# A change to a kernel

A Trainium2 kernel in raw Bass. Each change is traced through the code before it is run; then its result is given, and at the end why.

## The inputs

From the reference program:

~~~python
D_MODEL = 2048
BATCH = 1
SEQ = 256
DEPTH = 1
CHUNK = 64
D_MIX = D_MODEL
NORM_EPS = 1e-6
DSA_WIDTH = D_MIX // 2
DSA_HEAD_DIM = 128
DSA_HEADS = DSA_WIDTH // DSA_HEAD_DIM
IDX_HEADS = 16
IDX_DIM = 64
TOPK_MAX = 256
ROPE_THETA = 10000.0
RWKV_WIDTH = D_MIX - DSA_WIDTH
RWKV_HEAD_DIM = 64
RWKV_HEADS = RWKV_WIDTH // RWKV_HEAD_DIM
DECAY_LORA = 64
AICL_LORA = 64
GATE_LORA = 160
GN_EPS = 64e-5
N_GROUPS = 4
EXPERTS_PER_GROUP = 4
N_EXPERTS = N_GROUPS * EXPERTS_PER_GROUP
TOP_K_IN_GROUP = 2
D_EXPERT = 512
DSA_SPLITS = (DSA_WIDTH, DSA_WIDTH, DSA_WIDTH, IDX_HEADS * IDX_DIM, IDX_DIM, IDX_HEADS)
RWKV_SPLITS = (RWKV_WIDTH, DECAY_LORA, RWKV_WIDTH, RWKV_WIDTH, AICL_LORA, GATE_LORA)
DSA_COLS = sum(DSA_SPLITS)
RWKV_COLS = sum(RWKV_SPLITS)
IN_COLS = DSA_COLS + RWKV_COLS
A_HEADS = 8
A_EXPAND = 128
A_HEAD_V = 128
A_WIDTH = A_HEADS * A_EXPAND
A_CHUNK = 16
B_GROUPS = ((128, 1), (512, 4), (2048, 16))
B_HEADS_PER_GROUP = 4
B_HEAD_DIM = 64
C_WIDTH = 768
def setup_inputs(seed=0):
    out = dict(first_inputs(seed))
    for name, value in second_inputs(seed + 1).items():
        if name != "x":
            out[name + "_2"] = value
    return out
def setup_inputs(seed=0):
    import zlib
    import numpy as np
    out = dict(_drawn_inputs(seed))
    spreads = {}
    factors = {'q_gain': 7.277,
     'k_gain': 8.0,
     'k_k': 22.336,
     'k_a': 3.0,
     'ln_x_w': 6.824,
     'ln_x_b': 26.91,
     'b_route_group': 8.0,
     'b_route_expert': 29.315,
     'rel_bias_2': 49.662,
     'mix_norm_pre_2': 5.194,
     'mix_norm_post_2': 86.251,
     'b_gate_2': 37.926,
     'hgrn_norm_w_2': 53.989,
     'conv_b_2': 64.0,
     'conv_ln_g_2': 200.0,
     'conv_ln_b_2': 200.0,
     'mlp_norm_pre_2': 21.656,
     'mlp_norm_post_2': 88.651,
     'g_ffn': 4.797}
    for name, (base, spread) in spreads.items():
        noise = np.random.default_rng([zlib.crc32(name.encode()), seed]).standard_normal(out[name].shape)
        drawn = base * np.exp(spread * noise) if base else spread * noise
        out[name] = __import__('jax').numpy.asarray(drawn.astype(out[name].dtype))
    for name, factor in factors.items():
        out[name] = (out[name] * factor).astype(out[name].dtype)
    return out
~~~

## The kernel

This version passes the check below. Parts that the changes do not touch are left out, as marked.

~~~python
from contextlib import ExitStack
import numpy as np
import concourse.bass as bass
from concourse import mybir
F32 = mybir.dt.float32
F32R = mybir.dt.float32r
U32 = mybir.dt.uint32
ALU = mybir.AluOpType
ACT = mybir.ActivationFunctionType
AX = mybir.AxisListType
P = 128
D = 2048
S = 256
T = S // P
KT = D // P
RING = 8
FEW = 4
KC = 4
# ... lines 19 to 21 left out
IH, ID = 16, 64
AW = NH * HD
RH, RN = 16, 64
TOPK = 64
QCH = 64
LW, LA, LG = 64, 64, 160
DSA_COLS = 3 * AW + IH * ID + ID + IH
RW_COLS = 3 * AW + LW + LA + LG
IN1 = DSA_COLS + RW_COLS
W1 = IN1 // 24
NG, EPG = 4, 4
NE = NG * EPG
FE = 512
SLICES = 16
GH, GK = 8, 128
GW = GH * GK
BH, BD = 12, 64
# ... lines 39 to 66 left out
        block = u // (2 * h) == w // (2 * h)
# ... lines 68 to 77 left out
    half = width // 2
    inv = np.float32(10000.0) ** (-np.arange(half, dtype=np.float32) * np.float32(2.0 / width))
    ang = (np.arange(S, dtype=np.float32)[:, None] * inv[None, :]).astype(np.float32)
    both = np.stack([np.cos(ang.astype(np.float64)), np.sin(ang.astype(np.float64))])
# ... lines 82 to 97 left out
COL = {}
# ... lines 99 to 103 left out
MAIN = COL["rw_ident"][0]
RW0, HG0, RT0 = COL["rw_ident"][0], COL["hg_diag"][0], COL["rt_ahead"][0]
def over(ap, axis, n):
    a = ap.unsqueeze(axis)
    shape = list(a.shape)
    shape[axis] = n
    return a.broadcast_to(shape)
class Steps:
    def __init__(self, engine, sem):
        self.engine, self.sem, self.n = engine, sem, 0
    def __call__(self, ins):
        self.n += 1
        ins.then_inc(self.sem, 1)
        self.engine.wait_ge(self.sem, self.n)
        return ins
class Ring:
    def __init__(self, nc, sem, buf):
        self.buf = buf
        self.full = [sem(f"slot{i}_full") for i in range(RING)]
        self.free = [sem(f"slot{i}_free") for i in range(RING)]
        self.loads, self.uses = [0] * RING, [0] * RING
    def packed(self, cols, slots):
        flat = self.buf[:].rearrange("p s k n -> p (s k n)")
        return flat[:, 0:slots * KC * cols].rearrange("p (s k n) -> p s k n", s=slots, n=cols)
    def load(self, sp, slot, src, k, cols=NB, view=None):
        sp.wait_ge(self.free[slot], k)
        dst = (self.buf if view is None else view)[:, slot, :, 0:cols]
        sp.dma_start(dst, src).then_inc(self.full[slot], 16)
    def first(self, sp, src, slots=RING, begin=0, view=None):
        for j in range(begin, slots):
            ap = src(0, j)
            self.load(sp, j, ap, self.loads[j] + 1, ap.shape[-1], view)
            self.loads[j] += 1
    def rest(self, sp, src, iters, body, slots=RING, beside=lambda i, j: None):
# ... lines 138 to 149 left out
    def done(self, engine, j, i, body, slots=RING):
        engine.wait_ge(self.free[j % slots], i * (body // slots) + (self.uses[j % slots] + j // slots + 2))
# ... lines 152 to 154 left out
class Split:
    HALF = KC // 2
    def __init__(self, stage, ring, act, body, ready=None, slots=RING, width=NB, view=None, align=512):
        self.view = ring.buf if view is None else view
        self.ring, self.act, self.body, self.nc = ring, act, body, stage.chip.nc
        self.ready, self.slots = ready is not None, slots
        self.w = [stage.sb(f"w_{n}", [P, 4, self.HALF, width], F32R, align) for n in ("hi", "lo")]
        self.a = ready if self.ready else [stage.sb(f"a_{n}", [P, KT, S], F32R, align) for n in ("hi", "lo")]
        self.hi_done, self.lo_done, self.half_used, self.act_hi, self.act_lo = (
            stage.sem(n) for n in ("hi_done", "lo_done", "half_used", "act_hi", "act_lo"))
# ... lines 165 to 167 left out
    def begin_scalar(self, sc, cols=lambda j: NB):
        for q in range(4):
            ks = slice(q * KC, (q + 1) * KC)
            self.nc.scalar.copy(self.a[0][:, ks], self.act[:, ks]).then_inc(self.act_hi, 1)
            if q < 2:
                self.hi(sc, q, 0, cols(q))
    def begin_vector(self, ve, cols=lambda j: NB):
        for q in range(4):
            ks = slice(q * KC, (q + 1) * KC)
            ve.wait_ge(self.act_hi, q + 1)
            self.nc.vector.tensor_tensor(self.a[1][:, ks], self.act[:, ks], self.a[0][:, ks].bitcast(F32),
                                         ALU.subtract).then_inc(self.act_lo, 1)
            if q < 2:
                self.lo(ve, q, 0, cols(q))
    def begin_tensor(self, pe):
        pe.sem_inc(self.half_used, 2)
    def part_hi(self, q):
        ks = slice(q * KC, (q + 1) * KC)
        self.nc.scalar.copy(self.a[0][:, ks], self.act[:, ks]).then_inc(self.act_hi, 1)
    def part_lo(self, ve, q):
        ks = slice(q * KC, (q + 1) * KC)
        ve.wait_ge(self.act_hi, q + 1)
        self.nc.vector.tensor_tensor(self.a[1][:, ks], self.act[:, ks], self.a[0][:, ks].bitcast(F32),
                                     ALU.subtract).then_inc(self.act_lo, 1)
    def chunks(self, make, engine, i, first, last, cols=lambda j: NB):
# ... lines 193 to 198 left out
    def done(self, engine, j, i=0):
# ... lines 200 to 202 left out
    def hi_half(self, sc, j, half, i, cols=NB):
        ring, slot = self.ring, j % self.slots
# ... lines 205 to 210 left out
        self.nc.scalar.copy(self.w[0][:, self._half(j, half), :, 0:cols],
                            self.view[:, slot, ks, 0:cols]).then_inc(self.hi_done, 1)
    def hi(self, sc, j, i, cols=NB):
        for half in range(2):
            self.hi_half(sc, j, half, i, cols)
    def lo_half(self, ve, j, half, i, cols=NB):
        ve.wait_ge(self.hi_done, self._halves(j, half, i))
        ks, q = slice(half * self.HALF, (half + 1) * self.HALF), self._half(j, half)
        self.nc.vector.tensor_tensor(self.w[1][:, q, :, 0:cols], self.view[:, j % self.slots, ks, 0:cols],
                                     self.w[0][:, q, :, 0:cols].bitcast(F32), ALU.subtract).then_inc(self.lo_done, 1)
    def lo(self, ve, j, i, cols=NB):
        for half in range(2):
            self.lo_half(ve, j, half, i, cols)
    def use_half(self, pe, j, half, out, parts, k0, first, last, cols=NB, tiles=T, i=0):
# ... lines 225 to 234 left out
        mm.then_inc(self.half_used if half == 0 else self.ring.free[j % self.slots], 1)
    def use(self, pe, j, i, out, parts, k0, first, last, cols=NB, tiles=T):
        if not self.ready:
            pe.wait_ge(self.act_lo, k0 // KC + 1)
        for half in range(2):
# ... lines 240 to 246 left out
def inverse_root(nc, step, x, y, tmp, asked, rooted):
    step.engine.sem_inc(asked, 1)
    step.engine.wait_ge(rooted, 1)
    step(nc.vector.reciprocal(y, y))
    step(nc.vector.tensor_tensor(tmp, y, y, ALU.mult))
    step(nc.vector.tensor_tensor(tmp, tmp, x, ALU.mult))
    step(nc.vector.tensor_scalar(tmp, tmp, -0.5, 1.5, ALU.mult, ALU.add))
    step(nc.vector.tensor_tensor(y, y, tmp, ALU.mult))
def root(nc, x, y, asked, rooted):
    nc.scalar.wait_ge(asked, 1)
    nc.scalar.activation(y, x, ACT.Sqrt).then_inc(rooted, 1)
class Chip:
    def __init__(self, nc, ctx, dram):
        self.nc, self.dram = nc, dram
        self.psum = ctx.enter_context(nc.psum_tensor("psum", [P, 8, 512], F32))
        self.const = ctx.enter_context(nc.sbuf_tensor("const", [P, MAIN], F32))
        self.ring = Ring(nc, lambda n: ctx.enter_context(nc.semaphore(n)),
                         ctx.enter_context(nc.sbuf_tensor("ring", [P, RING, KC, NB], F32)))
        self.cols = ctx.enter_context(nc.sbuf_tensor("cols", [P, P], F32))
        self.warm = ctx.enter_context(nc.sbuf_tensor("warm", [P, 1], F32))
    def c(self, name):
        at, n = COL[name]
        return self.const[:, at:at + n]
    def warm_root(self):
        self.nc.scalar.activation(self.warm[:], self.c("ones")[:, 0:1], ACT.Sqrt)
class Stage:
    def __init__(self, chip, name):
        self.chip, self.name, self.ctx, self.sems = chip, name, ExitStack(), []
    def __enter__(self):
        return self
    def __exit__(self, *error):
        if error[0] is None:
            for sem in self.sems:
                self.chip.nc.gpsimd.sem_clear(sem)
                self.chip.nc.release_semaphore(sem)
        return self.ctx.__exit__(*error)
    def sb(self, name, shape, dt=F32, align=32):
        return self.ctx.enter_context(self.chip.nc.sbuf_tensor(f"{self.name}_{name}", shape, dt, align_bytes=align))
    def sem(self, name):
        self.sems.append(self.chip.nc.alloc_semaphore(f"{self.name}_{name}"))
# ... lines 287 to 292 stand in the diff
               ("conv_b_2", CT), ("conv_ln_g_2", CT), ("conv_ln_b_2", CT), ("hgrn_lb_logits_2", GH)):
# ... lines 294 to 338 stand in the diff
        self.mean, self.rs, self.tmp = (st.sb(f"n_{n}", [P, T]) for n in ("mean", "rs", "tmp"))
        self.dve, self.asked, self.rooted, self.scaled, self.turned, self.left, self.left2 = (
            st.sem(f"n_{n}") for n in ("dve", "asked", "rooted", "scaled", "turned", "left", "left2"))
        self.groups = KT // 2
    def bank(self, g):
        return self.chip.psum[:, 2 + g % 6]
    def root(self):
        root(self.chip.nc, self.mean[:], self.rs[:], self.asked, self.rooted)
    def factors(self, ve):
        nc, step = self.chip.nc, Steps(ve, self.dve)
        step(nc.vector.tensor_reduce(self.mean[:], self.sums, AX.X, ALU.add))
        step(nc.vector.tensor_scalar(self.mean[:], self.mean[:], 1.0 / D, 1e-6, ALU.mult, ALU.add))
        inverse_root(nc, step, self.mean[:], self.rs[:], self.tmp[:], self.asked, self.rooted)
    def scale(self, q):
        at = slice(q * NB, (q + 1) * NB)
        for t in range(T):
            ins = self.chip.nc.vector.tensor_scalar(self.y[:, t, at], self.x[:, t, at], self.rs[:, t:t + 1], None, ALU.mult)
            ins.then_inc(self.scaled, 1)
    def tensor(self, pe):
        nc = self.chip.nc
        for g in range(self.groups):
            pe.wait_ge(self.scaled, T * (g // 2 + 1))
            if g >= 6:
                pe.wait_ge((self.left, self.left2)[g % 2], (g - 6) // 2 + 1)
            turn(nc, pe, self.bank(g), self.chip.c("ident"),
                 [self.y[:, t, k * P:(k + 1) * P] for k in (2 * g, 2 * g + 1) for t in range(T)], self.turned)
    def leave_scalar(self, sc, q):
        g = 2 * q
        sc.wait_ge(self.turned, g + 1)
        for k in (2 * g, 2 * g + 1):
            ins = self.chip.nc.scalar.activation(self.out[:, k], self.bank(g)[:, k % 2 * S:(k % 2 + 1) * S], ACT.Identity,
                                                 scale=self.gain[:, k:k + 1],
# ... lines 371 to 380 left out
    def parts_hi(self, sc, split):
        self.leave_scalar(sc, 0)
        for q in range(KC):
            if q + 1 < KC:
                self.leave_scalar(sc, q + 1)
            sc.wait_ge(self.left, q + 1)
            sc.wait_ge(self.left2, q + 1)
            split.part_hi(q)
    def parts_lo(self, ve, split, first, second):
        self.leave_vector(ve, 0)
        first()
        for q in range(KC):
            if q + 1 < KC:
                self.leave_vector(ve, q + 1)
            split.part_lo(ve, q)
            if q == 0:
                second()
class Modulation:
    def __init__(self, chip, ctx):
        nc = chip.nc
        self.chip, self.used, self.loaded, self.left, self.start = chip, 0, 0, 0, 0
        self.row = ctx.enter_context(nc.sbuf_tensor("ada_row", [P, NB], F32))
        self.copied, self.stored = (ctx.enter_context(nc.semaphore(f"ada_{n}")) for n in ("copied", "stored"))
        at = CC["c_2"][0]
        self.c = lambda k: chip.cols[:, at + k:at + k + 1].broadcast_to([P, 32])
        self.bank = lambda part: chip.psum[:, 7]
# ... lines 407 to 411 left out
    def spares(self, st, tiles, totals, conditioned):
        self.tiles, self.totals, self.conditioned = tiles, totals, conditioned
        self.filled = [st.sem(f"filled{n}") for n in range(3)]
        self.spent, self.summed = st.sem("spent"), st.sem("summed")
# ... lines 416 to 418 left out
        part, half = divmod(group, 2)
# ... lines 420 to 422 left out
    def spare_sync(self, sp):
        w = self.chip.dram["w_ada_2"][0]
        for u in range(self.units):
# ... lines 426 to 430 left out
            sp.dma_start(self.tiles[u % 3], w[k * P:(k + 1) * P, at:at + D // 2]).then_inc(self.filled[u % 3], 16)
    def spare_vector(self, ve):
        nc, at = self.chip.nc, CC["c_2"][0]
        for u in range(self.units):
# ... lines 435 to 437 left out
            if u == 0:
                ve.wait_ge(self.conditioned, 1)
            if k == 0 and group >= 2:
                ve.wait_ge(self.summed, group - 1)
# ... lines 442 to 448 left out
    def spare_tensor(self, pe):
        nc = self.chip.nc
        for group in range(self.units // KT):
            part, half = divmod(group, 2)
            yield self.spare_tick(group * KT + KT - 1) + 4
            if half == 0 and part:
                pe.wait_ge(self.copied, part)
# ... lines 456 to 460 left out
            mm.then_inc(self.summed, 1)
    def spare_scalar(self, sc):
        for part in range(self.SPARE // KT):
            yield self.spare_tick(part * 2 * KT + 2 * KT - 1) + 6
            sc.wait_ge(self.summed, 2 * part + 2)
# ... lines 466 to 469 left out
        ring = self.chip.ring
# ... lines 471 to 473 left out
        ring, n = self.chip.ring, (upto - self.start) // RING
        ring.loads, ring.uses = [x + n - 1 for x in self.loads], [x + n for x in self.uses]
    def load(self, sp, upto):
        for j in range(self.loaded, upto):
            self.chip.ring.load(sp, j % RING, self.source(0, 0), self.loads[j % RING] + (j - self.start) // RING)
            self.loaded += 1
    def use(self, pe, n):
        ring, nc = self.chip.ring, self.chip.nc
        for j in range(self.used, self.used + n):
            part, k = divmod(j, KT)
            if k == 0 and part:
                pe.wait_ge(self.copied, part)
            pe.wait_ge(ring.full[j % RING], 16 * (self.uses[j % RING] + (j - self.start) // RING + 1))
            self.product(pe, j, ring.buf[:, j % RING]).then_inc(ring.free[j % RING], 1)
# ... lines 488 to 509 left out
def rwkv(chip, mixT, x1, vt, bonus, ada):
    nc, d, bank = chip.nc, chip.dram, chip.psum
# ... lines 512 to 519 left out
    half = lambda i: slice(H * i, H * i + H)
    heads = lambda a: a.rearrange("p t (h c) -> p t h c", h=RH)
    with Stage(chip, "rw") as st:
# ... lines 523 to 528 left out
        norm, stat, newton = (st.sb(n, [P, T, RH]) for n in ("norm", "stat", "newton"))
# ... lines 530 to 537 left out
        rows = pool_[:, 7168:7168 + 3 * AW].rearrange("p (j n) -> p j n", j=3)
# ... lines 539 to 541 left out
        tmp = rk = y
# ... lines 543 to 550 left out
        X, Av, v, v_prev, Ga, mu_v = part(0), part(0), part(2), part(3), part(3), flat(state[:])
# ... lines 552 to 554 left out
        slot = lambda a, t, hp, q: a[:, ((t * 2 + hp) * Q + q) * H:((t * 2 + hp) * Q + q + 1) * H]
# ... lines 556 to 567 left out
        at = lambda r0, a, n: d["proj1"][r0:r0 + S, DSA_COLS + a:DSA_COLS + a + n].rearrange("(t p) n -> p t n", p=P)
# ... lines 569 to 768 left out
                        mm = nc.tensor.transpose(bank[0:n, j, t * P:(t + 1) * P], cur[:, t, at_:at_ + n], chip.c("ident"))
# ... lines 770 to 966 left out
    nc, d, ring, bank = chip.nc, chip.dram, chip.ring, chip.psum
# ... lines 968 to 972 left out
    pair = lambda b: slice((b % 2) * T, (b % 2) * T + T)
# ... lines 974 to 977 left out
        split = Split(st, ring, mixT, body, slots=FEW)
        lnr = st.sb("lnr", [P, 2, AW])
        norm, stat, newton = (st.sb(n, [P, T, RH]) for n in ("norm", "stat", "newton"))
        x_in, left, rows_in, dve, centred, squared, asked, rooted, ready, turned, moved = (
            st.sem(n) for n in ("x_in", "left", "rows_in", "dve", "centred", "squared", "asked", "rooted", "ready",
                                "turned", "moved"))
# ... lines 984 to 1098 left out
CAP, AT = (0, P, 86, 64), (0, 0, P, P + 86)
# ... lines 1100 to 1104 left out
    def __init__(self, chip, st):
        self.d = chip.dram
        self.w, self.b = st.sb("w", [P, KT, NG + NE]), st.sb("b", [P, NG + NE])
        self.masks = st.sb("masks", [P, NCONST - RT0])
        self.w_in, self.b_in, self.masks_in = (st.sem(n) for n in ("w_in", "b_in", "masks_in"))
    def load(self, sp):
        w, b, d = self.w, self.b, self.d
        sp.dma_start(w[:, :, 0:NG], d["w_route_group"][0].rearrange("(k p) n -> p k n", p=P)).then_inc(self.w_in, 16)
        sp.dma_start(w[:, :, NG:], d["w_route_expert"][0].rearrange("(k p) n -> p k n", p=P)).then_inc(self.w_in, 16)
        sp.dma_start(b[:, 0:NG], row(d["b_route_group"])).then_inc(self.b_in, 16)
        sp.dma_start(b[:, NG:], row(d["b_route_expert"])).then_inc(self.b_in, 16)
        sp.dma_start(self.masks[:], d["consts"][:, RT0:NCONST]).then_inc(self.masks_in, 16)
def normed_parts(chip, name, x, y, parts, gain, ada, inputs):
    nc, bank = chip.nc, chip.psum
    with Stage(chip, name) as st:
        mean, scale, tmp = st.sb("mean", [P, T]), st.sb("scale", [P, T]), st.sb("tmp", [P, T])
        summed, dve, asked, rooted, scaled, turned, hi_made, lo_made = (
            st.sem(n) for n in ("summed", "dve", "asked", "rooted", "scaled", "turned", "hi_made", "lo_made"))
        groups = KT // 2
        src = lambda k: bank[:, k // 2 % 4, k % 2 * S:(k % 2 + 1) * S]
        with nc.Block() as block:
            @block.sync
            def _(sp):
                inputs.load(sp)
                ada.load(sp, 80)
# ... lines 1130 to 1165 left out
class Routing:
    def __init__(self, ctx, nc):
        sb = lambda n, s, dt=F32, align=32: ctx.enter_context(nc.sbuf_tensor(f"rt_{n}", s, dt, align_bytes=align))
        self.order = sb("order", [P, NG], mybir.dt.int32)
        self.share, self.slot_share = sb("share", [P, T, EPG]), sb("slot_share", [P, NG, EPG])
        self.parts = [sb(f"a_{n}", [P, KT, S], F32R, ALIGN) for n in ("hi", "lo")]
        self.slot_parts = sb("s", [P, KT, T * PITCH], F32R)
# ... lines 1173 to 1176 left out
        at = group[ROUNDS[s][0]] * EPG + ROUNDS[s][1]
# ... lines 1178 to 1180 left out
    nc, d, bank = chip.nc, chip.dram, chip.psum
# ... lines 1182 to 1191 left out
        tmp = st.sb("tmp", [P, T, NG, EPG])
        size, rank, of = st.sb("size", [P, NG]), st.sb("rank", [P, NG]), st.sb("of", [P, NG, NG])
        place, mine, where = st.sb("place", [P, T]), st.sb("mine", [P, T]), st.sb("where", [P, T, NG])
        ahead, orders = st.sb("ahead", [P, T, NG]), st.sb("orders", [P, NG])
# ... lines 1196 to 1211 left out
            def _(sp):
                sp.wait_ge(ordered, 1)
                chip.ring.first(sp, expert_chunk(sp, rt, source))
# ... lines 1215 to 1384 left out
    both = "U0 t U1 d0 U2 d1 U3 d2 d3 U4 u0 U5 u1 U6 u2 U7 u3 u4 T u5 D0 u6 D1 u7 D2 D3"
# ... lines 1386 to 1395 left out
    nc, ring, bank, d = chip.nc, chip.ring, chip.psum, chip.dram
# ... lines 1397 to 1399 left out
    tiles = lambda s: T if rank(s) == 0 else 1
    rows = lambda s: P if rank(s) == 0 else CAP[rank(s)]
    both = lambda s: rank(s) == BOTH
    wide = lambda s: T * rows(s) if both(s) else rows(s)
    half = CAP[BOTH]
# ... lines 1405 to 1411 left out
        split = Split(st, ring, None, body, ready=rt.parts, align=ALIGN)
# ... lines 1413 to 1417 left out
        act_done, he_done, turned, heT_hi, heT_lo, added, placed, returned = (
            st.sem(n) for n in ("act_done", "he_done", "turned", "heT_hi", "heT_lo", "added", "placed", "returned"))
# ... lines 1420 to 1436 left out
            def _(sp):
                chunk = expert_chunk(sp, rt, source)
                sp.wait_ge(ada.stored, 16 * 5)
                sp.dma_start(mod_rows, d["mod"][0:1, 0:5 * D].rearrange("a (r p) -> (a r) p", p=P)).then_inc(mod_in, 16)
                sp.dma_start(mod_bias, d["b_ada_2"][:, 0:5 * D].rearrange("a (r p) -> (a r) p", p=P)).then_inc(mod_in, 16)
                ring.rest(sp, chunk, 1, body)
                ring.first(sp, next_weights, FEW)
# ... lines 1444 to 1644 left out
    nc, ring, bank, d = chip.nc, chip.ring, chip.psum, chip.dram
# ... lines 1646 to 1652 left out
    pair = lambda b: 4 if b % 2 == 0 else 6
    base = lambda e: n_up + e * one
    at = lambda i, e, step, first: i * (per * step) + (e * step + first)
    with Stage(chip, "mlp") as st:
        split = Split(st, ring, act, body, slots=FEW)
        spare = ring.buf[:, FEW:].rearrange("p s k n -> p s (k n)")
        tiles, total = (spare[:, 0], spare[:, 1]), spare[:, 2]
# ... lines 1660 to 1662 left out
        norm = Normed(chip, st, x, out, n_sums[:], act, gain, shift)
        r_ss, r_rs, r_nt = (st.sb(n, [P, T]) for n in ("r_ss", "r_rs", "r_nt"))
        r_dve, r_asked, r_rooted, r_summed, n_summed, cleared = (
            st.sem(n) for n in ("r_dve", "r_asked", "r_rooted", "r_summed", "n_summed", "cleared"))
# ... lines 1667 to 1669 left out
        act_done, he_done, turned, heT_hi, heT_lo, added = (
            st.sem(n) for n in ("act_done", "he_done", "turned", "heT_hi", "heT_lo", "added"))
        weight, squares, warm = st.sb("weight", [P, D]), st.sb("squares", [P, T, D // NB]), st.sb("warm", [P, 1])
        ss, rs, nt = (st.sb(n, [P, T]) for n in ("ss", "rs", "nt"))
        rows_in, dve, squared, asked, rooted, summed, stored = (
            st.sem(n) for n in ("rows_in", "dve", "squared", "asked", "rooted", "summed", "stored"))
# ... lines 1676 to 1723 left out
                def step(i, e):
                    up(i, base(e))
                    down(i, e, base(e) + n_up)
                    pe.wait_ge(added, at(i, e, 4, 4))
                    turn_he(i, e)
# ... lines 1729 to 1765 left out
                def step(i, e):
                    turned_hi(i, e)
                    hi(i, base(e), 2, 6)
                    f(i, e, base(e) + 3)
                    hi(i, base(e), 6, one + 2)
# ... lines 1771 to 1815 left out
                def step(i, e):
                    turned_lo(i, e)
                    lo(i, base(e), 2, n_up + 2)
                    f(i, e)
                    for b in range(4):
                        lo(i, base(e), n_up + 2 + b, n_up + 3 + b)
                        add(i, e, b, base(e) + n_up + b)
# ... lines 1823 to 1872 left out
def turn(nc, pe, bank, ident, src, turned):
    for q, x in enumerate(src):
        mm = nc.tensor.transpose(bank[:, q * P:(q + 1) * P], x, ident)
    mm.then_inc(turned, 1)
# ... lines 1877 to 1879 left out
    def __init__(self, *parts):
        self.now, self.parts = 0, [[part, next(part)] for part in parts]
# ... lines 1882 to 1887 left out
        while any(due is not None for _, due in self.parts):
            self()
class Rooms:
    def __init__(self, chip, st):
        self.slots = chip.ring.buf[:, FEW:].rearrange("p s k n -> p (s k n)")
        self.work = None
        self.tab, self.most, self.total = st.sb("tab", [BUCKETS + 1, BH]), st.sb("most", [P, 2, 1]), st.sb("total", [P, 2, 1])
# ... lines 1895 to 1902 left out
        self.chip = chip
# ... lines 1904 to 1928 left out
        nc, step = self.chip.nc, Steps(ve, self.dve)
# ... lines 1930 to 1943 left out
        self.chip, self.start, self.stored = chip, start, stored
# ... lines 1945 to 1949 left out
        self.mean, self.var, self.rs, self.nt = (rooms.slot(2, n * S, S) for n in range(4))
# ... lines 1951 to 1965 left out
        for x, at in ((self.a, self.C0), (self.g, self.C0 + CW)):
            sp.dma_start(x, d["proj2"][:, at:at + CW].rearrange("(t p) n -> p t n", p=P)).then_inc(self.ag_in, 16)
    def tensor(self, pe, bias):
        chip, nc, bank = self.chip, self.chip.nc, self.chip.psum
# ... lines 1970 to 1989 left out
        nc, bank = self.chip.nc, self.chip.psum
# ... lines 1991 to 2005 left out
        nc, bank, acc, step = self.chip.nc, self.chip.psum, self.acc, Steps(ve, self.dve)
# ... lines 2007 to 2423 left out
class Merge:
    def __init__(self, chip, st, rooms, yT, part, post):
# ... lines 2426 to 2443 left out
def second_mixers(chip, x1, yT, gain, shift, sums, squares, weights, next_weights):
# ... lines 2445 to 2448 left out
    rows = d["proj2"].rearrange("(t p) (b n) -> b p t n", p=P, n=W2)
    pair = lambda n: slice(n % 2 * T, n % 2 * T + T)
    of_span = lambda b: slice(2 * b, 2 * b + T)
    with Stage(chip, "mx") as st:
        split = Split(st, ring, yT, body, slots=FEW)
        norm = Normed(chip, st, x1, chip.ring.buf[:, FEW:FEW + T].rearrange("p t k n -> p t (k n)"), sums[:], yT, gain, shift)
        braw, bias2, ones2 = st.sb("braw", [33, NB]), st.sb("bias2", [33, NB], F32R), st.sb("ones2", [33, P], F32R)
        rooms, early = Rooms(chip, st), ExitStack()
        out = early.enter_context(nc.sbuf_tensor("mx_out", [P, 2, T, NB], F32))
        n_work = 3 * KC * NB + RT0 - HG0 + GK + 4 * GH + 3 * T * GH
        rooms.work = early.enter_context(nc.sbuf_tensor("mx_work", [P, n_work], F32))
        evicted, b_in, b_hi, b_lo, b_used = (st.sem(n) for n in ("evicted", "b_in", "b_hi", "b_lo", "b_used"))
# ... lines 2461 to 2470 left out
        items = len(da.items)
        with nc.Block() as block:
# ... lines 2473 to 2510 left out
            def _(pe):
# ... lines 2512 to 2526 left out
                def product(j, i, q, half):
                    k = RANGES[q] * KC + half * split.HALF
                    b = next(b for b, (lo, hi) in enumerate(SPANS) if lo <= k < hi)
                    first, last = k == (0, GH, 12)[b], k == (GH - 2, GH, 10)[b]
# ... lines 2531 to 2575 left out
            def _(sc):
# ... lines 2577 to 2591 left out
                def square(b):
                    for t in range(T):
                        sc.wait_ge(mg.left, T * b + t + 1)
                        if b or t:
                            sc.wait_ge(mg.squared, T * b + t)
                        nc.scalar.activation(mg.junk[:], bank[:, of_span(b % 3).start + t], ACT.Square,
                                             accum_out=squares[:, t, b:b + 1]).then_inc(mg.squared, 1)
# ... lines 2599 to 2707 left out
class SparseAttention:
    A, B, C, E = 46, 68, 104, 156
    def __init__(self, chip, st, pool, lent, qkT, mixT, in_dram):
        self.chip, self.mixT, self.in_dram = chip, mixT, in_dram
        rows = lambda a, n: a.rearrange("p (t n) -> p t n", n=n)
# ... lines 2713 to 2773 left out
    def turn(self, pe, g):
        src, _ = self.turn_of(g)
        if g >= 3:
            pe.wait_ge(self.left, g - 2 if g <= IH // 4 else g - 1)
        turn(self.chip.nc, pe, self.chip.psum[:, 4 + g % 3], self.chip.c("ident"),
             [x[:, t, at:at + P] for x, t, at in src], self.turned)
    def tensor(self, pe):
# ... lines 2781 to 2792 left out
        for t in range(T):
            for h2 in range(IH // 2):
# ... lines 2795 to 2799 left out
                for j in range(2):
                    lo = j * ID
# ... lines 2802 to 2850 left out
    def scalar(self, sc):
# ... lines 2852 to 2873 left out
        for a in range(2):
            for t in range(T):
                for h in range(NH):
# ... lines 2877 to 2884 left out
                    nc.scalar.activation(self.junk[:, t, at], self.qk[:, a, t, at], ACT.Square,
                                         accum_out=self.ss[:, a, t, h:h + 1]).then_inc(self.squared, 1)
# ... lines 2887 to 2895 left out
        for m in range(len(self.pairs) + 2):
# ... lines 2897 to 2903 left out
            if m < len(self.pairs):
# ... lines 2905 to 2908 left out
                for j in range(2):
                    nc.scalar.activation(self.prob[:, m % 4, j, 0:keys(t)], self.logit[:, m % 4, j, 0:keys(t)], ACT.Exp,
                                         bias=self.most[:, m % 4, j:j + 1],
                                         accum_out=self.total[:, m % 4, j:j + 1]).then_inc(self.expd, 1)
            if 1 <= m <= len(self.pairs):
# ... lines 2914 to 2919 left out
                nc.scalar.copy(dst, src).then_inc(self.pt_left, 1)
# ... lines 2921 to 2936 left out
    def vector(self, ve):
# ... lines 2938 to 2940 left out
        tmp, w = self.tmp, self.w
# ... lines 2942 to 2955 left out
        ve.sem_inc(self.ready, 1)
# ... lines 2957 to 2969 left out
        def admit(t):
            for c in range(2):
                lo, adm = c * QCH, (2 * t + c + 1) * QCH
# ... lines 2973 to 2999 left out
        ve.wait_ge(self.rows_in, 64)
        for a in range(2):
# ... lines 3002 to 3013 left out
            ve.sem_inc(self.ready, 1)
        for m in range(len(self.pairs) + 1):
# ... lines 3016 to 3023 left out
            if m < len(self.pairs):
# ... lines 3025 to 3031 left out
                                                    ALU.mult, ALU.add))
                nc.vector.tensor_reduce(self.most[:, m % 4], x, AX.X, ALU.max, negate=True).then_inc(self.masked, 1)
BLOCKS1 = [9, 10, 11, 12, 13] + list(range(9)) + list(range(14, 24))
def first_stream(chip, pool, sums, qkT, actT, gain, weights, dst, first_row, ada):
    nc, ring, d, bank = chip.nc, chip.ring, chip.dram, chip.psum
    blocks = len(BLOCKS1)
    body = blocks * KC
    rows = dst[first_row:first_row + S].rearrange("(t p) (b n) -> b p t n", p=P, n=W1)
    pair = lambda n: slice(n % 2 * T, n % 2 * T + T)
    tiles = lambda a: a.rearrange("p (t n) -> p t n", t=T)
# ... lines 3042 to 3048 stand in the diff
        def in_dram(engine, n):
            for q in range(2):
                engine.wait_ge(stored[q], 16 * ((n + 1 - q) // 2))
        da = SparseAttention(chip, st, pool, flat[:, FEW * KC * NB:], qkT, actT, in_dram)
        free, totals = flat[:, FEW * KC * W1:FEW * KC * NB], st.sb("totals", [P, 2, D // 2])
        ada.spares(st, [free[:, n * (D // 2):(n + 1) * (D // 2)] for n in range(3)], [totals[:, n] for n in range(2)],
                   conditioned)
        with nc.Block() as block:
# ... lines 3057 to 3064 stand in the diff
                    if m < body:
                        ring.load(sp, m % FEW, weights(0, m), ring.loads[m % FEW] + m // FEW, W1, split.view)
                    tick()
                tick.rest()
                for n in range(FEW):
                    ring.loads[n] += body // FEW - 1
                    split.done(sp, body - FEW + n)
                sp.wait_ge(ada.spent, ada.units)
# ... lines 3073 to 3083 stand in the diff
                        if c == half == 0 and n >= 2:
                            pe.wait_ge(evicted, n - 1)
                        if n == 0 and half == 0:
                            pe.wait_ge(split.act_lo, c + 1)
                        split.use_half(pe, j, half, lambda t: bank[:, pair(n).start + t, 0:W1], split.parts, c * KC,
                                       c == half == 0, c == KC - 1 and half == 1, W1)
                        tick()
                tick.rest()
            @block.scalar
            def _(sc):
                tick = Ticks(da.scalar(sc), ada.spare_scalar(sc))
# ... lines 3095 to 3106 stand in the diff
                        if j + 2 < body:
# ... lines 3108 to 3132 stand in the diff
        ada.spared()
def load_order(d):
    win, wout = weight_blocks(d["w_in"][0], W1), weight_blocks(d["w_out"][0], NB)
    gate = d["w_e_gate"][0].rearrange("e (c k p) n -> e c p k n", p=P, k=KC)
    up = d["w_e_up"][0].rearrange("e (c k p) n -> e c p k n", p=P, k=KC)
    down = d["w_e_down"][0].rearrange("e (k p) (b n) -> e b p k n", p=P, n=NB)
    def staggered(i, j, n_up, per):
        one = n_up + KC
        m, q = i * per + (j - n_up) // one, (j - n_up) % one
        if isinstance(i, int) and m < 0:
            return True, 0, j
# ... lines 3144 to 3162 left out
    return {
        "win": lambda i, j: win[BLOCKS1[j // KC], j % KC],
        "wout": lambda i, j: chunk_of(wout, j // KC, j % KC),
        "moe": expert,
        "stream": stream,
        "mlp": mlp,
    }
def program(nc, d):
    src = load_order(d)
    with ExitStack() as ctx:
        chip = Chip(nc, ctx, d)
        gain = lambda n: chip.cols[:, CC[n][0]:CC[n][0] + KT]
        actT = ctx.enter_context(nc.sbuf_tensor("actT", [P, KT, S], F32))
# ... lines 3176 to 3183 stand in the diff
            vt, bonus = st.sb("vt", [P, T * AW]), st.sb("bonus", [P, T, RH])
            rwkv(chip, actT, x1, vt, bonus, ada)
            mix_output(chip, actT, x1, vt, bonus, ada, src["wout"], ada.source)
        ada.begin()
        modc = ctx.enter_context(nc.sbuf_tensor("modc", [P, 6 * KT], F32))
        squares = ctx.enter_context(nc.sbuf_tensor("squares", [P, T, D // NB], F32))
        with ExitStack() as moe:
            rt = Routing(moe, nc)
            y = actT[:].rearrange("p (t k) s -> p t (k s)", t=T)
            with Stage(chip, "rin") as rin:
                inputs = RouteInputs(chip, rin)
                normed_parts(chip, "norm_ffn", x1, y, rt.parts, gain("g_ffn"), ada, inputs)
                he, sums = y[:, 0, 0:T * FE].rearrange("p (t n) -> p t n", t=T), y[:, 1]
                back = y[:, 0, T * FE:T * FE + (NG - 1) * S].rearrange("p (r s) -> p r s", s=S)
                ada.end(80)
                route(chip, y, rt, back, gain("g_ffn"), ada, inputs, src["moe"])
            experts(chip, x1, rt, back, he, sums, ada, y[:, 0, D - 2 * P:], modc, squares, src["moe"], src["stream"])
        with ExitStack() as second:
            part = lambda j: modc[:, j * KT:(j + 1) * KT]
            squares2 = second.enter_context(nc.sbuf_tensor("squares2", [P, T, D // NB], F32))
            second_mixers(chip, x1, actT, part(1), part(0), squares, squares2, src["stream"], src["mlp"])
            h2T = second.enter_context(nc.sbuf_tensor("h2T", [P, KT, S], F32))
            y2 = actT[:].rearrange("p (t k) s -> p t (k s)", t=T)
            feed_forward(chip, h2T, y2, src["mlp"], 2, x1, squares2, part(4), part(3), 5, "mlp_norm_post_2")
_INS = ["x", "g_mix", "w_in", "rwkv_shift_mix", "q_gain", "k_gain", "w0", "w_decay_up", "a0", "w_aicl_up",
# ... lines 3209 to 3214 left out
def declare(nc, arrays):
# ... lines 3216 to 3219 left out
    d["proj2"] = nc.dram_tensor("proj2", (S, IN2), F32, kind="Internal").ap()
    d["bias_rows"] = nc.dram_tensor("bias_rows", (BH, P, BVEC), F32, kind="Internal").ap()
# ... lines 3222 to 3239 left out
~~~

## The check

Each version is built for the chip and then run in the instruction-level simulator with its race detector on. The run must end, and the outputs must be finite and agree with the reference within bounds. A version can fail by a data race, a semaphore race, a deadlock, NaN or inf, wrong values, a read of memory that it has not written, or a refusal by the build. The simulator fills memory that was never written with NaN and refuses most reads of bytes that still belong to an earlier tile. The race detector takes semaphore waits and drains, with what follows from them, as order. Queue order serves between TensorE's matmuls and transposes, except in the row-tile case below; on another engine it does not order a compute instruction's write after an earlier compute instruction's read, whatever the distance. It also counts as data races, when nothing orders them, two engines on one PSUM bank and 32-partition quadrant, reads included; two matmuls from different row tiles of one tiling mode into one bank and quadrant; and two Pool instructions in which different Q7 cores both read or both write the same 16 partitions, the cores being counted from each operand's start partition. A wait on an engine's compute instruction covers its earlier compute instructions. Most reads of SBUF or PSUM bytes last written under another tensor's name are refused, padding included.

## Change 1, to the kernel above

~~~diff
--- before.py
+++ after.py
@@ -287,6 +287,87 @@
         return self.sems[-1]
     def steps(self, engine, name):
         return Steps(engine, self.sem(name))
+class RawRows:
+    BANKS = 5
+    def __init__(self, chip, st, x, squares, sums, zero, split, gain):
+        self.chip, self.x, self.squares, self.sums, self.zero, self.split, self.gain = chip, x, squares, sums, zero, split, gain
+        self.rows = st.sb("raw_rows", [P, P])
+        self.mean, self.rs, self.tmp = (st.sb(f"raw_{n}", [P, T]) for n in ("mean", "rs", "tmp"))
+        (self.loaded, self.gain_in, self.rows_in, self.turned, self.copied, self.cleared, self.x_turned, self.summed,
+         self.dve, self.asked, self.rooted, self.factored) = (st.sem(f"raw_{n}") for n in (
+             "loaded", "gain_in", "rows_in", "turned", "copied", "cleared", "x_turned", "summed", "dve", "asked",
+             "rooted", "factored"))
+        self.x_in = [st.sem(f"raw_x_in{t}") for t in range(T)]
+        self.par = chip.psum[:, 7, 0:NPAR]
+        self.early = CC["g_mix"][1]
+    def src(self, k):
+        return self.chip.psum[:, 2 + k // 2 % self.BANKS, k % 2 * S:(k % 2 + 1) * S]
+    def sync(self, sp):
+        src = self.chip.dram["x"][0].rearrange("(t p) n -> t p n", p=P)
+        for t in range(T):
+            sp.dma_start(self.x[:, t], src[t]).then_inc(self.x_in[t], 16)
+    def pool(self, po):
+        self.chip.nc.gpsimd.memset(self.zero, 0.0).then_inc(self.cleared, 1)
+    def load(self, sc):
+        d = self.chip.dram
+        sc.dma_start(self.chip.const[:], d["consts"][:, 0:MAIN]).then_inc(self.loaded, 16)
+        for name, (at, n) in CC.items():
+            src = d[name]
+            if name == "conv_b_2" or len(src.shape) == 2:
+                src = src.rearrange("a (r p) -> (a r) p", p=P)
+            sc.dma_start(self.rows[at:at + n, :], src).then_inc(self.gain_in if name == "g_mix" else self.rows_in, 16)
+        sc.wait_ge(self.loaded, 16)
+        self.chip.warm_root()
+    def tensor(self, pe):
+        nc, ident = self.chip.nc, self.chip.c("ident")
+        pe.wait_ge(self.loaded, 16)
+        pe.wait_ge(self.gain_in, 16)
+        nc.tensor.transpose(self.par[:, 0:self.early], self.rows[0:self.early, :],
+                            ident[0:self.early, 0:self.early]).then_inc(self.turned, 1)
+        for t in range(T):
+            pe.wait_ge(self.x_in[t], 16)
+        for g in range(KT // 2):
+            if g >= self.BANKS:
+                pe.wait_ge(self.split.act_lo, (g - self.BANKS) // 2 + 1)
+            turn(nc, pe, self.chip.psum[:, 2 + g % self.BANKS], ident,
+                 [self.x[:, t, k * P:(k + 1) * P] for k in (2 * g, 2 * g + 1) for t in range(T)], self.x_turned)
+            if g == self.BANKS - 1:
+                pe.wait_ge(self.rows_in, 16 * (len(CC) - 1))
+                pe.wait_ge(self.copied, 1)
+                nc.tensor.transpose(self.par, self.rows[0:NPAR, :], ident[0:NPAR, 0:NPAR]).then_inc(self.turned, 1)
+    def part_hi(self, sc, q):
+        if q == 0:
+            sc.wait_ge(self.copied, 1)
+        for k in range(q * KC, (q + 1) * KC):
+            if k % 2 == 0:
+                sc.wait_ge(self.x_turned, k // 2 + 1)
+            self.chip.nc.scalar.activation(self.split.a[0][:, k], self.src(k), ACT.Identity,
+                                           scale=self.gain[:, k:k + 1]).then_inc(self.split.act_hi, 1)
+    def part_lo(self, ve, q):
+        for k in range(q * KC, (q + 1) * KC):
+            ve.wait_ge(self.split.act_hi, k + 1)
+            ins = self.chip.nc.vector.scalar_tensor_tensor(self.split.a[1][:, k], self.src(k), self.gain[:, k:k + 1],
+                                                           self.split.a[0][:, k].bitcast(F32), ALU.mult, ALU.subtract)
+        ins.then_inc(self.split.act_lo, 1)
+    def gains(self, ve):
+        ve.wait_ge(self.turned, 1)
+        self.chip.nc.vector.tensor_copy(self.chip.cols[:, 0:self.early], self.par[:, 0:self.early]).then_inc(self.copied, 1)
+    def columns(self, ve):
+        ve.wait_ge(self.turned, 2)
+        self.chip.nc.vector.tensor_copy(self.chip.cols[:, self.early:NPAR], self.par[:, self.early:]).then_inc(self.copied, 1)
+    def square(self, sc):
+        for t in range(T):
+            self.chip.nc.scalar.activation(self.squares[:, t], self.x[:, t], ACT.Square,
+                                           accum_out=self.sums[:, t]).then_inc(self.summed, 1)
+    def root(self):
+        root(self.chip.nc, self.mean[:], self.rs[:], self.asked, self.rooted)
+    def factors(self, ve):
+        nc, step = self.chip.nc, Steps(ve, self.dve)
+        ve.wait_ge(self.summed, T)
+        step(nc.vector.tensor_reduce(self.mean[:], self.sums, AX.X, ALU.add))
+        step(nc.vector.tensor_scalar(self.mean[:], self.mean[:], 1.0 / D, 1e-6, ALU.mult, ALU.add))
+        inverse_root(nc, step, self.mean[:], self.rs[:], self.tmp[:], self.asked, self.rooted)
+        ve.sem_inc(self.factored, 1)
 CC = {}
 _n = 0
 for _k, _r in (("g_mix", KT), ("g_ffn", KT), ("mix_norm_pre_2", KT), ("mlp_norm_pre_2", KT), ("c_2", KT),
@@ -294,45 +375,6 @@
     CC[_k] = (_n, _r)
     _n += _r
 NPAR = _n
-def load_parameters(chip, x, y, sums, zero, first_weights):
-    nc, ring, d = chip.nc, chip.ring, chip.dram
-    with Stage(chip, "par") as st:
-        rows = st.sb("rows", [P, P])
-        loaded, rows_in, turned, cleared = (st.sem(n) for n in ("loaded", "rows_in", "turned", "cleared"))
-        x_in = [st.sem(f"x_in{t}") for t in range(T)]
-        with nc.Block() as block:
-            @block.sync
-            def _(sp):
-                src = d["x"][0].rearrange("(t p) n -> t p n", p=P)
-                for t in range(T):
-                    sp.dma_start(x[:, t], src[t]).then_inc(x_in[t], 16)
-                ring.first(sp, first_weights, 3, 0, ring.packed(W1, FEW))
-            @block.tensor
-            def _(pe):
-                for slot in range(RING):
-                    pe.sem_inc(ring.free[slot], 1)
-                pe.wait_ge(loaded, 16)
-                pe.wait_ge(rows_in, 16 * len(CC))
-                nc.tensor.transpose(chip.psum[:, 0, 0:NPAR], rows[0:NPAR, :],
-                                    chip.c("ident")[0:NPAR, 0:NPAR]).then_inc(turned, 1)
-            @block.vector
-            def _(ve):
-                nc.vector.memset(zero, 0.0).then_inc(cleared, 1)
-                ve.wait_ge(turned, 1)
-                nc.vector.tensor_copy(chip.cols[:, 0:NPAR], chip.psum[:, 0, 0:NPAR]).then_inc(cleared, 1)
-            @block.scalar
-            def _(sc):
-                sc.dma_start(chip.const[:], d["consts"][:, 0:MAIN]).then_inc(loaded, 16)
-                for name, (at, n) in CC.items():
-                    src = d[name]
-                    if name == "conv_b_2" or len(src.shape) == 2:
-                        src = src.rearrange("a (r p) -> (a r) p", p=P)
-                    sc.dma_start(rows[at:at + n, :], src).then_inc(rows_in, 16)
-                sc.wait_ge(loaded, 16)
-                chip.warm_root()
-                for t in range(T):
-                    sc.wait_ge(x_in[t], 16)
-                    nc.scalar.activation(y[:, t], x[:, t], ACT.Square, accum_out=sums[:, t])
 class Normed:
     def __init__(self, chip, st, x, y, sums, out, gain, shift=None):
         self.chip, self.x, self.y, self.sums, self.out, self.gain, self.shift = chip, x, y, sums, out, gain, shift
@@ -3042,7 +3084,7 @@
     flat = ring.buf[:].rearrange("p s k n -> p (s k n)")
     with Stage(chip, "in1") as st:
         split = Split(st, ring, actT, body, slots=FEW, width=W1, view=ring.packed(W1, FEW))
-        norm = Normed(chip, st, tiles(pool[:, 0:T * D]), tiles(pool[:, T * D:]), sums, actT, gain)
+        raw = RawRows(chip, st, tiles(pool[:, 0:T * D]), tiles(pool[:, T * D:]), sums, qkT[0:1, 0:RW_COLS], split, gain)
         out = st.sb("out", [P, 2, T, W1])
         evicted, zeroed, conditioned = (st.sem(n) for n in ("evicted", "zeroed", "conditioned"))
         stored = [st.sem(f"stored{n}") for n in range(2)]
@@ -3057,8 +3099,10 @@
             @block.sync
             def _(sp):
                 tick = Ticks(da.sync(sp), ada.spare_sync(sp))
+                raw.sync(sp)
+                ring.first(sp, weights, FEW, 0, split.view)
+                sp.wait_ge(raw.cleared, 1)
                 sp.dma_start(d["proj1"][0:1, DSA_COLS:IN1], qkT[0:1, 0:RW_COLS]).then_inc(zeroed, 16)
-                ring.first(sp, weights, FEW, 3, split.view)
                 for j in range(body):
                     tick()
                     m = j + FEW
@@ -3073,11 +3117,16 @@
                 sp.wait_ge(da.ov_left, len(da.pairs))
                 sp.wait_ge(zeroed, 16)
                 in_dram(sp, blocks)
+            @block.gpsimd
+            def _(po):
+                raw.pool(po)
             @block.tensor
             def _(pe):
                 tick = Ticks(da.tensor(pe), ada.spare_tensor(pe))
+                for slot in range(RING):
+                    pe.sem_inc(ring.free[slot], 1)
                 split.begin_tensor(pe)
-                norm.tensor(pe)
+                raw.tensor(pe)
                 for j in range(body):
                     n, c = divmod(j, KC)
                     for half in range(2):
@@ -3095,12 +3144,12 @@
                 def store(n):
                     sc.wait_ge(evicted, n + 1)
                     sc.dma_start(rows[BLOCKS1[n]], out[:, n % 2]).then_inc(stored[n % 2], 16)
-                norm.root()
+                raw.load(sc)
                 for j in range(2):
+                    raw.part_hi(sc, j)
                     split.hi(sc, j, 0, W1)
-                norm.parts_hi(sc, split)
-                at, n = CC["c_2"]
-                nc.scalar.activation(chip.cols[:, at:at + n], chip.cols[:, at:at + n], ACT.Silu).then_inc(conditioned, 1)
+                raw.part_hi(sc, 2)
+                at, n_ = CC["c_2"]
                 for j in range(body):
                     n, c = divmod(j, KC)
                     for half in range(2):
@@ -3108,25 +3157,45 @@
                             split.hi_half(sc, j + 2, half, 0, W1)
                         if c == half == 0 and n > 0:
                             store(n - 1)
+                        if j == 0 and half == 1:
+                            raw.part_hi(sc, 3)
+                        if j == 1 and half == 1:
+                            raw.square(sc)
+                        if j == KC - 1 and half == 0:
+                            raw.root()
+                            sc.wait_ge(raw.copied, 2)
+                            nc.scalar.activation(chip.cols[:, at:at + n_], chip.cols[:, at:at + n_],
+                                                 ACT.Silu).then_inc(conditioned, 1)
                         if c == KC - 1 and half == 1:
                             split.done(sc, j)
+                            if n == 0:
+                                sc.wait_ge(raw.factored, 1)
                             if n >= 2:
                                 sc.wait_ge(stored[n % 2], 16 * (n // 2))
-                            nc.scalar.copy(out[:, n % 2], bank[:, pair(n), 0:W1]).then_inc(evicted, 1)
+                            for t in range(T):
+                                ins = nc.scalar.activation(out[:, n % 2, t], bank[:, pair(n).start + t, 0:W1],
+                                                           ACT.Identity, scale=raw.rs[:, t:t + 1])
+                            ins.then_inc(evicted, 1)
                         tick()
                 tick.rest()
                 store(blocks - 1)
             @block.vector
             def _(ve):
                 tick = Ticks(da.vector(ve), ada.spare_vector(ve))
-                norm.factors(ve)
-                for q in range(KC):
-                    norm.scale(q)
-                norm.parts_lo(ve, split, lambda: split.lo(ve, 0, 0, W1), lambda: split.lo(ve, 1, 0, W1))
+                raw.gains(ve)
+                for j in range(2):
+                    raw.part_lo(ve, j)
+                    split.lo(ve, j, 0, W1)
+                raw.part_lo(ve, 2)
                 for j in range(body):
                     for half in range(2):
                         if j + 2 < body:
                             split.lo_half(ve, j + 2, half, 0, W1)
+                        if j == 0 and half == 1:
+                            raw.part_lo(ve, 3)
+                            raw.columns(ve)
+                        if j == KC - 1 and half == 0:
+                            raw.factors(ve)
                         tick()
                 tick.rest()
         ring.used(1, body, FEW)
@@ -3176,8 +3245,6 @@
         ada = Modulation(chip, ctx)
         with Stage(chip, "pro") as st:
             pool, qkT, sums0 = st.sb("pool", [P, 2 * T * D]), st.sb("qkT", [P, 2 * NH * S]), st.sb("sums", [P, T, 1])
-            tiles = lambda n: pool[:, n * T * D:(n + 1) * T * D].rearrange("p (t n) -> p t n", t=T)
-            load_parameters(chip, tiles(0), tiles(1), sums0, qkT[0:1, 0:RW_COLS], src["win"])
             first_stream(chip, pool, sums0[:], qkT, actT, gain("g_mix"), src["win"], d["proj1"], 1, ada)
         x1 = ctx.enter_context(nc.sbuf_tensor("x1", [P, T, D], F32))
         with Stage(chip, "rws") as st:
~~~

### Trace

1. The diff, in order.
 - `RawRows` added: SBUF `raw_rows`, three [P,T] stats, twelve `raw_*` semaphores plus `raw_x_in0/1`. x is transposed into PSUM banks 2..6, parameters into bank 7.
 - `load_parameters` removed, with its `loaded`, `rows_in`, `turned`, `x_in` waits, the `cleared` increments, the block's end, and the `ring.free` seeding.
 - `first_stream`: `norm` becomes `raw`. Sync now loads x and four ring slots, then waits `raw.cleared` before the zero store. Pool does the memset.
 - Tensor seeds `ring.free`, then runs `raw.tensor`.
 - Scalar runs `raw.load`, `part_hi` 0..3, `square`, `root` and Silu, and evicts `out` with scale `rs`.
 - Vector runs `gains`, `part_lo` 0..3, `columns` and `factors`.
 - The caller drops `load_parameters`.

2. Ring start. Does sync block on `ring.free`? `load` waits `free[slot] >= loads[j]+1 = 1`, and the PE opens with `pe.sem_inc(ring.free[slot], 1)` for all eight slots, before any wait printed in its own list. `ring.first(sp, weights, FEW, 0, ...)` takes slots 0..3 and leaves each `loads` at 1, the same total as the old 3+1 split. Later loads wait `1 + m//4`, unchanged. Code that runs inside `Ticks(...)` before a generator's first yield is left out.

3. The zero row. The Pool memset of `qkT[0:1, ...]` increments `cleared`, and sync waits for 1 before its DMA reads it. The DMA's completion goes to `zeroed`, with a wait at the end; whether a da writer waits on `zeroed` is in left-out lines.

4. Constants and gain. PE waits `loaded >= 16`, `gain_in >= 16` (one DMA, g_mix), then transposes rows 0..15 into bank 7 columns 0..15 and sets `turned` to 1. Vector `gains` waits 1, copies to `cols[:, 0:16]`, and sets `copied` to 1. Scalar `part_hi(0)` waits `copied >= 1`. The gain is therefore written before both readers; the vector wrote it itself, and its next op waits on `act_hi >= 1`, which follows the scalar's `copied` wait. That closes vector read-after-write too.

5. Second parameter transpose. At g = 4 the PE waits `rows_in >= 16*(len(CC)-1)` and `copied >= 1`, so the vector's read of bank 7 is complete before the rewrite. `columns` waits `turned >= 2`. Silu waits `copied >= 2`. These are ordered.

6. Bank reuse by PE. Groups 0..7 go to banks 2,3,4,5,6,2,3,4. Group 5 waits `act_lo >= 1`, after `part_lo(0)` has read k 0..3 (banks 2 and 3). Group 6 waits for 1 as well, bank 3. Group 7 waits for 2, after k 4..7 (banks 4 and 5). Scalar's reads precede through `act_hi`. PE versus readers is sound here.

7. Progress. Scalar `part_hi(0)` needs `x_turned` 2, available from groups 0..1. `part_hi(1)` needs 4, `part_hi(2)` needs 6, and group 5 needs only `act_lo` 1. `part_hi(3)` needs 8; group 7 needs `act_lo` 2, which vector reaches before its loop. Product c = 3 waits `act_lo >= 4`, from `part_lo(3)` issued at j = 0, half 1; ahead of that stand only the halves of chunk 2, whose slot is loaded and whose `half_used` comes from product j = 0 (which needs `act_lo` 1). No cycle is visible.

8. Scalar against vector inside one bank. The source is `psum[:, 2 + k // 2 % self.BANKS, k % 2 * S:(k % 2 + 1) * S]`. k = 0 gives bank 2 columns 0..255; k = 1 gives bank 2 columns 256..511. Both span 128 partitions, hence all four quadrants. Is a scalar read of k = 1 ordered with the vector read of k = 0?
 - Scalar, `part_hi(0)`: k = 0 waits `x_turned >= 1`, reads bank 2, sets `act_hi` 1. k = 1 has no wait at all (`if k % 2 == 0`), reads bank 2, sets `act_hi` 2.
 - Vector, `part_lo(0)`: k = 0 waits `act_hi >= 1` and reads bank 2. That wait covers the scalar's k = 0 only.
 - In the other direction, the scalar waits on nothing from the vector between its k = 0 and k = 1; `copied >= 1` was met before both, and signals `gains`, an earlier instruction.
 So scalar k = 1 and vector k = 0 both read bank 2 and neither is ordered before the other. Disjoint columns do not help: the Trainium skill's PSUM page says that ScalarE and VectorE reads of one bank and quadrant collide even at disjoint columns, with PSUM_COLLISION and mostly wrong data.

9. Does any timing or transitive chain rescue this? The scalar's k = 1 is issued directly behind k = 0, while the vector starts k = 0 once k = 0's increment lands, so they overlap in time. The pattern repeats: for k = 6 and 7 (bank 5) vector waits `act_hi >= 7` while scalar k = 7 runs; for k = 14 and 15 (bank 4, 7 % 5 = 2) vector k = 14 waits 15 with scalar k = 15 free. Across banks, vector k = 1 waits 2 while scalar k = 2 reads bank 3, which is harmless; the fault lies in each even/odd pair. The removed `Normed` path kept engines apart by group: `leave_scalar` took g = 2q, a separate bank from the vector's share.

10. Operand legality. `scalar_tensor_tensor` has one PSUM input, one SBUF input and an SBUF pointer scalar, all starting at partition 0; only one PSUM tensor. Legal. `activation` into F32R SBUF with a [P,1] scale is legal.

11. Product into banks 2,3 at n = 1 (j = 4) comes after the PE's `act_lo >= 4` wait at j = 3, so raw's readers are done. `da.turn` into banks 4..6 could meet `part_lo(3)` reading bank 4; the waits before its first group are left out.

12. Factors. `square` reads x after `x_turned` waits, which follow the PE's `x_in` waits. `summed` reaches 2, vector `factors` waits 2, and `root` on scalar sits at j = 3, half 0, after `square` at j = 1. Eviction waits `factored >= 1` at n = 0, then scales by `rs[:, t:t+1]`. The row scaling commutes with the product, so values would be right. Whether `squares` (pool's second half) is shared with a da writer this early is in left-out lines.

13. Weighing. Semaphore counts, progress and arithmetic hold on the printed lines. The scalar k = 1 against vector k = 0 pair on bank 2 is unordered on every schedule and is met near the start of the stream, ahead of the unresolved questions on bank 4 and the pool. The expected failure is a PSUM bank conflict reported as a data race.

Verdict before the run: it fails with a data race (chance of passing: 4 in 100).

### Result

The version failed with a data race.

~~~text
PsumBankConflict: PSUM bank conflict (core 0): DVE READ(psum) and the earlier Activation READ(psum) both use PSUM bank 2, partitions 0-31, and nothing orders them: the earlier instruction is Activation instruction #13 and engine DVE is only synchronized with Activation instructions through #12.
Prior Instruction I-3225 : ACT Activation out=[dt.float32r@in1_a_hi_set+256:[[4096, 128], [1, 256]]] in=[dt.float32@psum_set+1280:[[4096, 128], [1, 256]], 0, dt.float32@cols_set+1:[[128, 128], [1, 1]], 0] func=ActivationFunctionType.Identity  update:S[in1_act_hi]++1
Current Instruction I-4081 : DVE TensorScalarPtr wait:S[in1_act_hi]>=1 out=[dt.float32r@in1_a_lo_set:[[4096, 128], [1, 256]]] in=[dt.float32@psum_set+1024:[[4096, 128], [1, 256]], dt.float32@cols_set:[[128, 128], [1, 1]], dt.float32@in1_a_hi_set:[[4096, 128], [1, 256]]] op0=AluOpType.mult reverse0=False op1=AluOpType.subtract reverse1=False apply_transpose=False is_tensor_scalar_addr=False is_scalar_tensor_tensor=True is_tensor_tensor_scan=False negate_second_output=False 
~~~

## Trying a fix

Step 8 names it: I-3225 is scalar k = 1 (`psum_set+1280`), I-4081 vector k = 0 (`+1024`, `act_hi>=1`), both in bank 2. In `part_lo` the wait must cover both scalar reads of a pair: 2, 4, ..., 16; one line serves every bank.

~~~diff
--- before.py
+++ after.py
@@ -346,5 +346,5 @@
     def part_lo(self, ve, q):
         for k in range(q * KC, (q + 1) * KC):
-            ve.wait_ge(self.split.act_hi, k + 1)
+            ve.wait_ge(self.split.act_hi, k // 2 * 2 + 2)
             ins = self.chip.nc.vector.scalar_tensor_tensor(self.split.a[1][:, k], self.src(k), self.gain[:, k:k + 1],
                                                            self.split.a[0][:, k].bitcast(F32), ALU.mult, ALU.subtract)
~~~

Each vector read now follows both scalar reads of its bank; the bank's next scalar read follows `act_lo` through the PE's rewrite and `x_turned`. The last wait of each `part_lo` stays 4, 8, 12 or 16, so no new cycle arises. Hidden risks rest on left-out lines: a spare vector wait on `conditioned` before `factors`, or an early pool writer against `square`. Those are likely placed later, so passing is favoured. Chance of passing: 77 in 100.

The patched version passed the check.

The run confirms the pairwise wait for the simulator; the patched version was not run on a chip. The patch cures the fault: the vector starts on a bank only once the scalar has finished both slices. It gives up just the overlap inside a bank. The forecast's doubts about `conditioned` and pool writers, and its "likely placed later", were guesses at left-out lines. The pass shows no failure from them there.

## Why change 1 failed

The rule that decides is that two engines on one bank and quadrant need an order, reads included. It comes from the stated check and the Trainium skill's PSUM page. Before the change, `Split.part_hi` and `Split.part_lo` read `self.act` in SBUF, so their per-part count of `act_hi` guarded no PSUM bank. The PSUM exit was split by group, and `leave_scalar` took both k of its bank.

The same page measured ScalarE reads against VectorE reads of one bank as colliding, mostly with wrong data, so on a chip the reads can return wrong data when they overlap. That is not run for this kernel.

The trace in hindsight. The trace's forecast was right. Step 8 decided it, and step 9 carried the pair correctly to banks 5 and 4. Step 7 is loose in two details. It says that ahead of `part_lo(3)` "stand only the halves of chunk 2", but a `tick()` stands between those halves, and what it issues, if anything, is left out. It also speaks of the halves of chunk 2 "whose `half_used` comes from product j = 0". Of a product's two halves only half 0 increments `half_used`; half 1 increments `self.ring.free[j % self.slots]`. The progress conclusion stands, although the waits of `hi_half` are left out, so that part rested on a guess. The patched version's pass settles, for the simulator, the doubts on left-out lines in step 2 (ticks), step 3 (`zeroed`), step 11 (`da.turn` on bank 4) and step 12 (`squares` in the pool). None of them is a second fault there.

To carry over. When work moves so that two of TensorE, ScalarE and VectorE access the same PSUM bank, check that any two accesses by different engines to one 32-partition quadrant of it are ordered, reads included, even when their columns do not overlap.
